# A change to a kernel

A Trainium2 kernel in raw Bass. Each change is traced through the code before it is run; then its result is given, and at the end why.

## The inputs

From the reference program:

~~~python
D_MODEL = 1024
BATCH = 1
SEQ = 256
DEPTH = 2
DEC_BATCH = 8
DEC_SEQ = 8
PAST_LEN = 2048
PAGE_SIZE = 128
A_HEADS = 8
A_HEAD = 64
A_WIDTH = A_HEADS * A_HEAD
LORA_W = 64
LORA_A = 64
LORA_G = 160
SHIFT_W = 3 * A_WIDTH + LORA_W + LORA_A + LORA_G
A_SPLITS = [A_WIDTH, 2 * A_WIDTH, 3 * A_WIDTH, 3 * A_WIDTH + LORA_W, 3 * A_WIDTH + LORA_W + LORA_A]
GN_EPS_A = 64e-5
B_HEADS = 8
B_DK = 64
B_DV = 128
B_QK = B_HEADS * B_DK
B_V = B_HEADS * B_DV
RET_W = 2 * B_QK + 2 * B_V
RET_CHUNK = 128
ROPE_BASE = 10000.0
GN_EPS_B = 1e-5
IN_W = SHIFT_W + RET_W + 2 * D_MODEL
D_FF = -(-8 * D_MODEL // (3 * 256)) * 256
RMS_EPS = 1e-6
kernel_name = 'hybrid_rwkv7_retention_decoder'
_drawn_inputs = setup_inputs
def setup_inputs(seed: int = 0) -> dict:
    key = jax.random.key(seed)
    ks = jax.random.split(key, 32)
    f32 = jnp.float32
    nrm = lambda k, shape, s: jax.random.normal(k, shape, f32) * s
    gain = lambda k, shape: 1.0 + 0.05 * jax.random.normal(k, shape, f32)
    return {
        'x_prompt': nrm(ks[0], (BATCH, SEQ, D_MODEL), 1.0),
        'x_sample': nrm(ks[1], (DEC_BATCH, DEC_SEQ, D_MODEL), 1.0),
        'state_wkv': nrm(ks[2], (DEPTH, DEC_BATCH, A_HEADS, A_HEAD, A_HEAD), 0.1),
        'state_ret': nrm(ks[3], (DEPTH, DEC_BATCH, B_HEADS, B_DK, B_DV), 0.1),
        'state_shift': nrm(ks[4], (DEPTH, DEC_BATCH, SHIFT_W), 1.0),
        'norm_mix_pre': gain(ks[5], (DEPTH, D_MODEL)),
        'w_in': nrm(ks[6], (DEPTH, D_MODEL, IN_W), D_MODEL ** -0.5),
        'mu_shift': jax.random.uniform(ks[7], (DEPTH, SHIFT_W), f32),
        'w0': jax.random.uniform(ks[8], (DEPTH, A_WIDTH), f32, -6.0, 0.0),
        'lora_w_up': nrm(ks[9], (DEPTH, LORA_W, A_WIDTH), 0.5 * LORA_W ** -0.5),
        'a0': nrm(ks[10], (DEPTH, A_WIDTH), 0.3),
        'lora_a_up': nrm(ks[11], (DEPTH, LORA_A, A_WIDTH), 0.5 * LORA_A ** -0.5),
        'lora_g_up': nrm(ks[12], (DEPTH, LORA_G, A_WIDTH), LORA_G ** -0.5),
        'k_k': 0.85 + 0.02 * jax.random.normal(ks[13], (DEPTH, A_WIDTH), f32),
        'k_a': gain(ks[14], (DEPTH, A_WIDTH)),
        'r_k': nrm(ks[15], (DEPTH, A_HEADS, A_HEAD), 0.1),
        'gn_a_gain': gain(ks[16], (DEPTH, A_WIDTH)),
        'gn_a_bias': nrm(ks[17], (DEPTH, A_WIDTH), 0.02),
        'w_out_a': nrm(ks[18], (DEPTH, A_WIDTH, D_MODEL), A_WIDTH ** -0.5),
        'gn_b_gain': gain(ks[19], (DEPTH, B_V)),
        'gn_b_bias': nrm(ks[20], (DEPTH, B_V), 0.02),
        'w_out_b': nrm(ks[21], (DEPTH, B_V, D_MODEL), B_V ** -0.5),
        'w_o': nrm(ks[22], (DEPTH, D_MODEL, D_MODEL), D_MODEL ** -0.5),
        'norm_mix_post': gain(ks[23], (DEPTH, D_MODEL)),
        'norm_ffn_pre': gain(ks[24], (DEPTH, D_MODEL)),
        'w_ffn_gate': nrm(ks[25], (DEPTH, D_MODEL, D_FF), D_MODEL ** -0.5),
        'w_ffn_up': nrm(ks[26], (DEPTH, D_MODEL, D_FF), D_MODEL ** -0.5),
        'w_ffn_down': nrm(ks[27], (DEPTH, D_FF, D_MODEL), D_FF ** -0.5),
        'norm_ffn_post': gain(ks[28], (DEPTH, D_MODEL)),
    }
def setup_inputs(seed=0):
    import zlib
    import numpy as np
    out = dict(_drawn_inputs(seed))
    spreads = {}
    factors = {'gn_a_bias': 3.285, 'gn_b_bias': 2.971}
    for name, (base, spread) in spreads.items():
        noise = np.random.default_rng([zlib.crc32(name.encode()), seed]).standard_normal(out[name].shape)
        drawn = base * np.exp(spread * noise) if base else spread * noise
        out[name] = __import__('jax').numpy.asarray(drawn.astype(out[name].dtype))
    for name, factor in factors.items():
        out[name] = (out[name] * factor).astype(out[name].dtype)
    return out
~~~

## The kernel

This version passes the check below. Parts that the changes do not touch are left out, as marked.

~~~python
import numpy as np
import concourse.bass as bass
from concourse import mybir
from concourse.alu_op_type import AluOpType as ALU
from contextlib import ExitStack
DEPTH, D, KT = 2, 1024, 8
TP, NSEQ, SEQ_S = 256, 8, 8
TS = NSEQ * SEQ_S
T = TP + TS
HP, C = 4, 64
NST = HP + 1
NCHUNK = TP // C
DFF = 2816
FK = DFF // 128
A_W, B_QK, B_V = 512, 512, 1024
SHIFT_W = 1824
ZA = 15
ZW = 1 + TP + NSEQ * (1 + SEQ_S)
T_ZA, T_QK, T_V, T_GATE, T_GAB = 0, 15, 23, 31, 39
T_WOA, T_WOB, T_WO, T_GU, T_DOWN, NT = 55, 59, 67, 75, 119, 141
G_WOA, G_WOB, G_WO, G_GU, G_DOWN, NG = 55, 63, 71, 79, 123, 131
RING, EARLY = 3, 6
# ... lines 23 to 33 left out
F_ID, F_BLK, F_PERM, F_ONES, F_I2, F_BD, F_SEQ, F_EPS, NFX = 0, 128, 256, 384, 512, 576, 578, 586, 589
# ... lines 35 to 41 left out
    + [("lora", i) for i in range(4, 8)] + [("za", 9), ("kk", 0)] + [("lora", i) for i in range(8, 12)] \
    + [("za", j) for j in range(10, 13)] + [("sum", 0)] + [("za", 13), ("za", 14)]
SAMPLE = NCHUNK
SEQ = [("w", 0), ("u", 0), ("ys", 0), ("w", 1), ("u", 1), ("ys", 1), ("as0", SAMPLE), ("w", 2), ("as1", SAMPLE), ("u", 2),
# ... lines 46 to 54 stand in the diff
EVAC_AT = {n: i + 1 for i, n in enumerate(EVAC)}
OPS_AFTER = {("u", SAMPLE): [("x0", SAMPLE)], ("y", SAMPLE): [("x1", SAMPLE)], ("s0", SAMPLE): [("x2", SAMPLE)],
             ("s1", SAMPLE): [("x3", SAMPLE)]}
OPS = [n for step in SEQ for n in OPS_AFTER.get(step, [])]
OPS_AT = {n: i + 1 for i, n in enumerate(OPS)}
def seq_place(name, c):
    if c == SAMPLE:
        return {"w": (3, 0), "u": (3, 256), "y": (2, 0)}[name]
# ... lines 63 to 69 stand in the diff
    ACT = mybir.ActivationFunctionType
    AX = mybir.AxisListType
    ctx = ExitStack()
    with ctx:
# ... lines 74 to 78 left out
        def at(name, kb, cols, dt=F32):
            assert kb * KB + cols * 4 <= 126 * KB
            return nc.alloc_sbuf_tensor_at(name, [128, cols], dt, offset=int(arena_base + kb * KB))
        w_raw = [sb(f"w_raw{i}", 1024) for i in range(RING)]
        w_hi = [sb(f"w_hi{i}", 1024, F32R) for i in range(RING)]
        w_lo = [sb(f"w_lo{i}", 1024, F32R) for i in range(RING)]
# ... lines 85 to 88 left out
        qk_raw = nc.alloc_sbuf_tensor_at("qk_raw", [128, 8 * T], F32, offset=int(ya_base))
        fx = sb("fx", NFX)
# ... lines 91 to 113 left out
        v_f = [at("v_f0", 109, T), at("v_f1", 110.25, T)]
        wu_s = at("wu_s", 98, 256)
        asr = at("asr", 36, 512)
        v_exp, u_exp = [at("v_exp0", 20, 512), at("v_exp1", 22, 512)], [at("u_exp0", 32, 512), at("u_exp1", 34, 512)]
# ... lines 118 to 126 stand in the diff
        kdk, kexp = at("kdk", 90, 256), at("kexp", 91, 1024)
        ret_tb = [at("ret_t0", 95, 512), at("ret_t1", 97, 512)]
        dmask = at("dmask", 109, R_DQ)
        q_bd, st0, st1, sts = at("q_bd", 119, 640), at("st0", 121.5, 512), at("st1", 123.5, 256), at("sts", 124.5, 128)
# ... lines 131 to 138 left out
        dense = [ctx.enter_context(nc.psum_tensor(f"dense{i}", [128, 512], F32)) for i in range(3)]
        core = [ctx.enter_context(nc.psum_tensor(f"core{i}", [128, 512], F32)) for i in range(5)]
# ... lines 141 to 143 left out
        class Signal:
            def __init__(self, name, per_layer, unit):
                self.sem = ctx.enter_context(nc.semaphore(name))
                self.per_layer, self.unit = per_layer, unit
            def __call__(self, layer, k):
                return self.sem, (layer * self.per_layer + k) * self.unit
        def many(n, *names, unit=1):
            return [Signal(name, n, unit) for name in names]
# ... lines 152 to 154 left out
        w_loaded = many(NT // RING, *(f"w_loaded{i}" for i in range(RING)), unit=16)
# ... lines 156 to 161 left out
        dve_step, = many(DVE_STEPS, "dve_step")
        dense_evac_a, = many(63, "dense_evac_a")
        dense_evac_v, = many(60, "dense_evac_v")
        (lora_loaded, shift_loaded, mask_loaded, trig_loaded, s0st_loaded, ret0_loaded,
         shift_stored, wkvs_stored, wkvp_stored, retp_stored) = many(
            1, "lora_loaded", "shift_loaded", "mask_loaded", "trig_loaded", "s0st_loaded",
            "ret0_loaded", "shift_stored", "wkvs_stored", "wkvp_stored", "retp_stored", unit=16)
        rcs_loaded, dmask_loaded = many(1, "rcs_loaded", "dmask_loaded", unit=16)
        rett_loaded = many(HP, "rett_loaded0", "rett_loaded1", unit=16)
        rets_stored = many(HP, "rets_stored0", "rets_stored1", unit=16)
# ... lines 172 to 184 left out
        kk_sum, kk_max, bonus_sum, mean_a, cent_a, var_a, log_a = many(
            HP, "kk_sum", "kk_max", "bonus_sum", "mean_a", "cent_a", "var_a", "log_a")
# ... lines 187 to 193 left out
        seq_done, = many(len(SEQ), "seq_done")
        seq_evac, = many(len(EVAC), "seq_evac")
        v_feat, v_turned, v_tok_ready = many(8, "v_feat", "v_turned", "v_tok_ready")
# ... lines 197 to 204 stand in the diff
            return low_made(layer, n + 1)
        def used(layer, n):
            if n >= T_DOWN:
# ... lines 208 to 223 left out
        def evacuated_by(layer, g):
            if T_V <= g < T_GATE:
# ... lines 226 to 229 left out
            return dense_evac_v(layer, sum(on_dve)) if on_dve[g] else dense_evac_a(layer, sum(not v for v in on_dve) - 8 * (g >= T_GATE))
        def c4(t):
            return t[:, 0:4 * T].rearrange("p (c t) -> p c t", c=4)
        def ch(t, c, lo=0, hi=T):
            return t[:, c * T + lo:c * T + hi]
# ... lines 235 to 248 left out
        def bc(ap, axis, n):
            shape = list(ap.shape)
            return ap.unsqueeze(axis).broadcast_to(shape[:axis] + [n] + shape[axis:])
        ident, blk, perm, ones = (fx[:, o:o + 128] for o in (F_ID, F_BLK, F_PERM, F_ONES))
        i2 = fx[:, F_I2:F_I2 + C]
# ... lines 254 to 258 left out
        def mask(o):
            return bc(mk[:, o:o + C], 1, 4)
# ... lines 261 to 272 left out
        before = [max([i for i in range(n) if rounds[i][2] == rounds[n][2]], default=-1) for n in range(len(rounds))]
# ... lines 274 to 278 left out
        def _(sp):
# ... lines 280 to 282 left out
            for n in range(DEPTH * NT):
                if n >= RING:
                    sp.wait_ge(*low_ready((n - RING) // NT, (n - RING) % NT))
                sp.dma_start(w_raw[n % RING][:, :], wts[n]).then_inc(w_loaded[n % RING].sem, 16)
# ... lines 287 to 290 left out
        def _(pool):
            def plus_one(t, s):
                return pool.tensor_tensor(pairs(t, s, C), pairs(t, s, C), bc(i2, 1, 4), ALU.add)
# ... lines 294 to 304 left out
        def _(act):
            act.dma_start(fx[:, :], fixed).then_inc(fixed_loaded, 16)
# ... lines 307 to 323 left out
            def high_all(upto):
                while made[0] <= min(upto, DEPTH * NT - 1):
                    n = made[0]
                    act.wait_ge(*w_loaded[n % RING](0, n // RING + 1))
                    if n >= RING:
                        act.wait_ge(*used((n - RING) // NT, (n - RING) % NT))
                    act.activation(w_hi[n % RING][:, :], w_raw[n % RING][:, :], ACT.Copy).then_inc(hi_ready.sem, 1)
                    made[0] += 1
            high_all(RING - 1)
            act.wait_ge(fixed_loaded, 16)
            act.wait_ge(x_summed.sem, 1)
            act.activation(root[:, :], core[0][:, 0:T], ACT.Ln, bias=fx[:, F_EPS:F_EPS + 1], scale=1.0 / D).then_inc(root_log, 1)
            act.wait_ge(root_log, 1)
            act.activation(root[:, :], root[:, :], ACT.Exp, scale=-0.5).then_inc(x_rooted.sem, 1)
            for layer in range(DEPTH):
# ... lines 339 to 342 left out
                def inverse_root(dst, src, scale, bias=0.0):
                    steps[0] += 1
                    tables(LN_EXP)
                    act.activation(dst, src, ACT.Ln, bias=bias, scale=scale).then_inc(act_step.sem, 1)
                    act.wait_ge(*act_step(layer, steps[0]))
                    return act.activation(dst, dst, ACT.Exp, scale=-0.5)
                def eps(i):
                    return fx[:, F_EPS + i:F_EPS + i + 1]
# ... lines 351 to 361 left out
                def za(j):
                    act.wait_ge(*finished(layer, j))
                    high(j + RING)
                    if j == 0:
                        act.wait_ge(*zpad_edge(layer, 1))
                    ps = dense[j % 3]
                    act.activation(zpad[:, j * ZW + 1:j * ZW + 1 + TP], ps[:, 0:TP], ACT.Copy)
                    act.activation(zpad[:, j * ZW + 1 + TP:(j + 1) * ZW].rearrange("p (s t) -> p s t", s=NSEQ)[:, :, 1:],
                                        ps[:, TP:T].rearrange("p (s t) -> p s t", s=NSEQ), ACT.Copy).then_inc(dense_evac_a.sem, 1)
                def lora_out(n):
# ... lines 372 to 379 left out
                    ps = core[n % 5][:, 0:T]
                    if i < 4:
                        ins = act.activation(ch(sig, i), ps, ACT.Sigmoid, bias=vec("w0", i))
                    elif i < 8:
                        ins = act.activation(ch(a_gate, i - 4), ps, ACT.Sigmoid, bias=vec("a0", i - 4))
                    else:
                        ins = act.activation(ch(g_a, i - 8), ps, ACT.Copy)
# ... lines 387 to 393 left out
                for what, i in ZPLAN:
                    if what != "sum":
                        {"za": za, "lora": lora_out, "kk": keys}[what](i)
                def qk(j):
                    act.wait_ge(*finished(layer, j))
                    high(j + RING)
                    act.activation(ch(qk_raw, j - T_QK), dense[j % 3][:, 0:T], ACT.Copy).then_inc(dense_evac_a.sem, 1)
# ... lines 401 to 414 left out
                for n, (name, lv, s) in enumerate(rounds):
                    if name in ("vt", "tok"):
                        act.wait_ge(*round_done(layer, n + 1))
                        if name == "vt":
                            act.activation(pairs(v_st, s, C), core[s][:, 0:256].rearrange("p (m c) -> p m c", m=4), ACT.Copy).then_inc(evac_s.sem, 1)
# ... lines 420 to 425 stand in the diff
                        high(j + RING)
                        if j >= T_V + 2:
                            act.wait_ge(*v_turned(layer, j - T_V - 1))
                        act.activation(v_f[j % 2][:, :], dense[j % 3][:, 0:T], ACT.Copy).then_inc(v_feat.sem, 1)
                    if j > T_V:
                        h = j - 1 - T_V
                        act.wait_ge(*v_turned(layer, h + 1))
                        vt = v_tok[:, :].rearrange("p (b c) -> p b c", b=3)
                        ps = core[4][:, 0:384].rearrange("p (b c) -> p b c", b=3)
# ... lines 435 to 441 stand in the diff
                act.wait_ge(*seq_evac(layer, EVAC_AT["y", SAMPLE]))
                act.dma_start(dmask[:, :], rconst[:, 0:R_DQ]).then_inc(dmask_loaded.sem, 16)
                act.wait_ge(*wkvp_stored(layer, 1))
                def gates(lo, hi):
                    for j in range(lo, hi):
                        act.wait_ge(*finished(layer, j))
                        high(j + RING)
                        t, f = (s_gate, ACT.Silu) if j < T_GAB else (s_ga, ACT.Sigmoid) if j < T_GAB + 8 else (s_gb, ACT.Sigmoid)
                        tables(SILU if j < T_GAB else SIGMOID)
                        act.activation(ch(t, (j - T_GATE) % 8), dense[j % 3][:, 0:T], f).then_inc(dense_evac_a.sem, 1)
                for what, i in TAIL:
                    if what == "gate" and i == 0:
                        gates(T_GATE, T_GATE + 1)
                    elif what == "s" and i == HP - 1:
                        act.wait_ge(*seq_evac(layer, EVAC_AT["s3", SAMPLE]))
                        act.dma_start(wkv_s[layer], s0_st[:, :]).then_inc(wkvs_stored.sem, 16)
                    elif what == "var":
                        tables(LN_EXP)
                        act.wait_ge(*var_a(layer, i + 1))
                        act.activation(ch(sq_a, i), core[TAIL_USES.index((what, i)) % 3][:, 0:T], ACT.Ln, bias=eps(1), scale=1.0 / C)\
                            .then_inc(log_a.sem, 1)
                act.wait_ge(*log_a(layer, HP))
                tables(LN_EXP)
                act.activation(sq_a[:, :], sq_a[:, :], ACT.Exp, scale=-0.5).then_inc(root_a.sem, 1)
                gates(T_GATE + 1, T_GATE + 3)
                act.wait_ge(*wkvs_stored(layer, 1))
                act.dma_start(ret0[:, :], ret_d[layer]).then_inc(ret0_loaded.sem, 16)
                nxt = T_GATE + 4
                gates(nxt - 1, nxt)
                def roots_b(hp):
                    tables(LN_EXP)
                    for par in range(2):
                        act.wait_ge(*var_b(layer, 2 * hp + par + 1))
# ... lines 475 to 495 left out
                for i in range(8):
                    if i % 2 == 0:
                        act.wait_ge(*yb_done(layer, i // 2 + 1))
                    act.activation(ch(h_hi, i), ch(o_b, i), ACT.Copy).then_inc(yb_high.sem, 1)
# ... lines 500 to 511 left out
                project_out(lambda c: T_WO + c + 2, lambda c: T_WO + c + RING, G_WO, "mix_post")
# ... lines 513 to 535 left out
                assert steps[0] == ACT_STEPS, steps
# ... lines 537 to 539 left out
        def _(dve):
            def low(layer, n):
                dve.wait_ge(*hi_ready(layer, n + 1))
                r = n % RING
                dve.tensor_tensor(w_lo[r][:, :], w_raw[r][:, :], w_hi[r][:, :].bitcast(F32), ALU.subtract).then_inc(low_made.sem, 1)
            for n in range(RING):
                low(0, n)
# ... lines 547 to 549 left out
            for layer in range(DEPTH):
                vec = vec_of(layer)
                steps = [0]
                def link(ins):
                    steps[0] += 1
                    ins.then_inc(dve_step.sem, 1)
                    dve.wait_ge(*dve_step(layer, steps[0]))
                def split(hi, lo, src):
                    link(dve.tensor_copy(hi, src))
                    return dve.tensor_tensor(lo, src, hi.bitcast(F32), ALU.subtract)
                def norm_add(k, added, lows, after=None):
                    for c in range(KT):
                        dve.wait_ge(*y_squared(layer, (k - 1) * KT + c + 1))
                        if c:
                            ins = dve.tensor_tensor(acc[:, :], ch(sq8, 0) if c == 1 else acc[:, :], ch(sq8, c), ALU.add)
# ... lines 565 to 572 left out
                    for i, (lo, hi) in enumerate(X_GROUPS):
# ... lines 574 to 576 left out
                        dve.tensor_tensor(xs, xs, y, ALU.add).then_inc(added.sem, 1)
# ... lines 578 to 603 left out
                def shifted(j):
# ... lines 605 to 611 left out
                    dve.scalar_tensor_tensor(ch(zs, j, TP, T).rearrange("p (s t) -> p s t", s=NSEQ), seqs(diff), vec("mu", j), seqs(z),
                        ALU.mult, ALU.add).then_inc(zs_ready.sem, 1)
# ... lines 614 to 634 left out
                for i in range(HP):
                    link(dve.tensor_scalar(ch(bonus, i), ch(a_gate, i), vec("k_a", i), one_minus_ka[:, i:i + 1], ALU.mult, ALU.add))
                link(dve.tensor_tensor(zk, zk, bonus[:, :], ALU.mult))
                low(layer, T_QK + 3)
# ... lines 639 to 643 left out
                link(dve.tensor_copy(chunk_decay[:, :].rearrange("p (h m) -> p h m", h=HP), pi4[:, :, C - 1:TP:C]))
                link(dve.tensor_copy(seq_decay[:, :].rearrange("p (h s) -> p h s", h=HP), pi4[:, :, TP + SEQ_S - 1:T:SEQ_S]))
                def both(out_of, a, b, last=True):
                    for lo, hi, s0, s1 in ((0, TP, 0, HP), (TP, T, HP, NST)):
                        u, v = (t[:, :, lo:hi].rearrange("p h (m c) -> p h m c", c=C) for t in (a, b))
                        ins = dve.tensor_tensor(out_of(s0, s1), u, v, ALU.mult)
                        if s0 == 0 or last:
                            link(ins)
# ... lines 652 to 659 left out
                low(layer, T_QK + 4)
                both(in_ar(1), c4(zr), pi4)
                low(layer, T_QK + 5)
                both(in_st(k_st), c4(zk), pn4, last=False).then_inc(k_ready.sem, 1)
                low(layer, T_QK + 6)
# ... lines 665 to 668 left out
                link(dve.scalar_tensor_tensor(kk[:, :], kk[:, :], KK_SCALE ** 0.5, tmp4[:, :], ALU.mult, ALU.mult))
                low(layer, T_QK + 7)
                both(in_ar(0), c4(kk), pp4)
                low(layer, T_V)
                link(dve.tensor_tensor(a_gate[:, :], kk[:, :], a_gate[:, :], ALU.mult))
                both(in_st(b_st), c4(a_gate), pn4, last=False).then_inc(b_ready.sem, 1)
                for n in (1, 2):
                    low(layer, T_V + n)
                dve.wait_ge(*b_ready(layer, 1))
                for n, (name, lv, s) in enumerate(rounds):
# ... lines 679 to 684 left out
                    def masked(dst, src, m):
                        return dve.tensor_tensor(pairs(dst, s, C), src, mask(m), ALU.mult)
# ... lines 687 to 689 left out
                    elif name == "kt":
                        masked(makt, a_part, kind(s, M_STRT))
                        masked(mrk, r_part, kind(s, M_INC)).then_inc(evac_v.sem, 1)
                    elif name == "m":
                        masked(x_sq, p64, M_X1).then_inc(x_masked.sem, 1)
                        masked(m_sq, p64, kind(s, M_STR)).then_inc(evac_v.sem, 1)
                    elif name == "e":
# ... lines 697 to 703 left out
                def pv64(what, c):
                    b, o = seq_place(what, c)
                    return core[b][:, o:o + 256].rearrange("p (m c) -> p m c", m=4)
                def make(name):
                    h = int(name[1])
                    seqs = bc(fx[:, F_SEQ:F_SEQ + NSEQ], 2, C)
                    dve.tensor_tensor(v_exp[h % 2][:, :].rearrange("p (s c) -> p s c", s=NSEQ),
                                      bc(pairs(v_st, HP, C)[:, h, :], 1, NSEQ), seqs, ALU.mult)
                    return dve.tensor_tensor(u_exp[h % 2][:, :].rearrange("p (s c) -> p s c", s=NSEQ),
                                             bc(h4(wu_s)[:, h, :], 1, NSEQ), seqs, ALU.mult)
                def make_after(step):
                    for name, c in OPS_AFTER.get(step, []):
                        make(name).then_inc(seq_ops.sem, 1)
                def after_step(step):
                    name, c = step
                    dve.wait_ge(*seq_done(layer, SEQ_AT[step]))
# ... lines 720 to 722 left out
                    elif name == "u":
# ... lines 724 to 726 left out
                    elif name == "ys":
                        decay = bc(chunk_decay[:, :].rearrange("p (h m) -> p h m", h=HP)[:, :, c], 2, C)
                        if c:
                            link(dve.tensor_tensor(h4(s_st), h4(s_st), pv64("s", c), ALU.add))
# ... lines 731 to 734 left out
                    elif name == "as3":
                        dve.tensor_copy(asr[:, :], core[2][:, :]).then_inc(seq_evac.sem, 1)
                    elif name == "y":
                        dve.tensor_tensor(c4(y_a)[:, :, TP:T], pv64("y", c), ar_of(h4(asr, 128), 1), ALU.add).then_inc(seq_evac.sem, 1)
                    elif name in ("s0", "s1", "s2", "s3"):
                        h = int(name[1])
                        st = s0_st[:, h * 512:(h + 1) * 512]
                        link(dve.tensor_tensor(st, st, core[3 + h % 2][:, :], ALU.add))
# ... lines 743 to 773 stand in the diff
                    dve.wait_ge(*qbd_ready(layer, hp + 1))
                make_qbd(0)
                def finish_ya():
                    dve.wait_ge(*root_a(layer, 1))
                    for i in range(HP):
                        y = ch(y_a, i)
                        link(dve.scalar_tensor_tensor(y, y, vec("gna_g", i), ch(sq_a, i), ALU.mult, ALU.mult))
                        link(dve.scalar_tensor_tensor(y, y, vec("gna_b", i), ch(bonus, i), ALU.add, ALU.add))
                        link(dve.tensor_tensor(y, y, ch(g_a, i), ALU.mult))
                        split(ch(ya_hi, i), ch(ya_lo, i), y).then_inc(ya_ready.sem, 1)
                    dve.wait_ge(*ya_ready(layer, HP))
                def finish_yb(hp):
                    dve.wait_ge(*root_b(layer, hp + 1))
                    for i in (2 * hp, 2 * hp + 1):
                        o = ch(o_b, i)
                        link(dve.scalar_tensor_tensor(o, o, vec("gnb_g", i), ch(sq_b, i), ALU.mult, ALU.mult))
                        if i == 0:
                            dve.wait_ge(*evacuated_by(layer, T_GATE + 7))
                        ins = dve.scalar_tensor_tensor(o, o, vec("gnb_b", i), ch(s_gate, i), ALU.add, ALU.mult)
# ... lines 793 to 795 left out
                for hp in range(HP):
                    d3 = dmask[:, 0:2048].rearrange("p (h i) -> p h i", h=8)[:, 2 * hp:2 * hp + 2, :]
                    dve.wait_ge(*scores(layer, hp + 1))
                    link(dve.tensor_tensor(st0[:, :].rearrange("p (a i) -> p a i", a=2), core[0][:, :].rearrange("p (a i) -> p a i", a=2), d3, ALU.mult))
                    link(dve.tensor_tensor(st1[:, :].rearrange("p (a i) -> p a i", a=2), core[1][:, 0:256].rearrange("p (a i) -> p a i", a=2),
                       d3[:, :, 0:128], ALU.mult))
                    link(dve.tensor_tensor(sts[0:64, :], core[1][0:64, 256:384], dmask[0:64, R_DS + 128 * hp:R_DS + 128 * (hp + 1)], ALU.mult))
                    dk = rc_small[:, R_DK - R_DQ:R_KE - R_DQ].rearrange("p (b h) -> p b h", b=2)[:, :, 2 * hp:2 * hp + 2]
                    link(dve.tensor_tensor(kdk[:, :].rearrange("p (b a d) -> p b a d", b=2, a=2),
                       core[2][:, 0:256].rearrange("p (b a d) -> p b a d", b=2, a=2), bc(dk, 3, C), ALU.mult))
                    ke = rc_small[0:64, R_KE - R_DQ:].rearrange("p (s h) -> p s h", s=NSEQ)[:, :, 2 * hp:2 * hp + 2]
                    dve.tensor_tensor(kexp[0:64, :].rearrange("p (s a d) -> p s a d", s=NSEQ, a=2),
                       bc(core[2][0:64, 256:384].rearrange("p (a d) -> p a d", a=2), 1, NSEQ), bc(ke, 3, C), ALU.mult).then_inc(scored.sem, 1)
                    dve.wait_ge(*scored(layer, hp + 1))
                    fill = T_GATE + 7 + 5 * hp
                    if hp == 0:
                        low(layer, T_GATE + 6)
                    low(layer, fill)
# ... lines 814 to 817 left out
                    low(layer, fill + 1)
                    dve.wait_ge(*mixed(layer, hp + 1))
                    for par in range(2):
                        h = 2 * hp + par
                        link(dve.tensor_copy(ch(o_b, h, 0, TP), core[3 + par][:, 0:TP]))
                        link(dve.tensor_tensor(ch(o_b, h, TP, T), core[2][:, par * TS:(par + 1) * TS], rc_small[:, h * TS:(h + 1) * TS], ALU.mult))
                        dve.tensor_tensor(ch(o_b, h, TP, T), ch(o_b, h, TP, T), core[3 + par][:, TP:T], ALU.add).then_inc(mixed_evac.sem, 1)
# ... lines 825 to 827 left out
                    low(layer, fill + 2)
                    low(layer, fill + 3)
                    dve.wait_ge(*ret_upd(layer, hp + 1))
                    link(dve.tensor_copy(retp[:, 128 * hp:128 * (hp + 1)], core[0][:, 0:128]))
                    for par in range(2):
                        dve.wait_ge(*rett_loaded[par](layer, hp + 1))
                        dve.scalar_tensor_tensor(ret_tb[par][:, :], ret_tb[par][:, :], GAMMA8[2 * hp + par], core[1 + par][:, :], ALU.mult, ALU.add).then_inc(ret_upd_evac.sem, 1)
                        dve.wait_ge(*ret_upd_evac(layer, 2 * hp + par + 1))
                    for i in (2 * hp, 2 * hp + 1):
                        dve.wait_ge(*mean_b(layer, i + 1))
                        link(dve.scalar_tensor_tensor(ch(o_b, i), core[3 + i % 2][:, 0:T], -1.0 / 128, ch(o_b, i), ALU.mult, ALU.add))
                        dve.tensor_tensor(ch(sq_b, i), ch(o_b, i), ch(o_b, i), ALU.mult).then_inc(cent_b.sem, 1)
                    low(layer, fill + 4)
# ... lines 841 to 843 left out
                for g in range(G_WOA, G_WOB):
# ... lines 845 to 847 left out
                    if g % 2 == 0:
                        low(layer, T_WOA + RING + (g - G_WOA) // 2)
                    if g % 2 == 0:
                        for _ in range(3 if done < 6 else 2):
                            if done < 8:
                                dve.wait_ge(*yb_high(layer, done + 1))
                                dve.tensor_tensor(ch(h_lo, done), ch(o_b, done), ch(h_hi, done).bitcast(F32), ALU.subtract).then_inc(yb_ready.sem, 1)
# ... lines 855 to 857 left out
                for c in range(8):
# ... lines 859 to 862 left out
                    link(dve.tensor_tensor(tmp1[:, :], tmp1[:, :], ch(s_ga, c), ALU.add))
                    split(ch(m_hi, c), ch(m_lo, c), tmp1[:, :]).then_inc(m_ready.sem, 1)
                    low(layer, T_WOB + RING + c)
                    dve.wait_ge(*m_ready(layer, c + 1))
# ... lines 867 to 870 left out
                norm_add(1, x_mixed, lambda c: [(layer, T_WO + RING + c)], after=ffn_low)
                for n in range(RING, EARLY):
                    low(layer, T_GU + n)
                dve.wait_ge(*x_rooted(layer, 2))
                for q in range(FK // 2):
# ... lines 876 to 879 left out
                    for i in range(2):
# ... lines 881 to 884 left out
                        link(dve.tensor_tensor(up_g[i][:, :], up_g[i][:, :], silu_g[i][:, :], ALU.mult))
                        split(ch(f_hi, c), ch(f_lo, c), up_g[i][:, :]).then_inc(f_ready.sem, 1)
                        low(layer, T_GU + 4 * q + EARLY + i)
                    low(layer, T_GU + 4 * q + EARLY + 2)
                    low(layer, T_GU + 4 * q + EARLY + 3)
# ... lines 890 to 897 left out
                assert steps[0] == DVE_STEPS, steps
        @block.tensor
        def _(pe):
# ... lines 901 to 906 left out
            for layer in range(DEPTH):
                def mm(out, lhsT, rhs, start=True, stop=True):
                    return pe.matmul(out, lhsT, rhs, start=start, stop=stop)
# ... lines 910 to 933 left out
                def norm_sum(k):
                    pe.wait_ge(*squares(layer, k))
                    mm(core[0][:, 0:T], ones, acc[:, :]).then_inc(sum_done.sem, 1)
# ... lines 937 to 958 left out
                def lora_mm(n):
# ... lines 960 to 964 left out
                    ps, c = core[n % 5][:, 0:T], (i % 4) * 128
# ... lines 966 to 973 left out
                for what, i in ZPLAN:
# ... lines 975 to 979 left out
                    elif what == "sum":
                        pe.wait_ge(*kk_sq(layer, 1))
                        pe.wait_ge(*lora_evac(layer, 12))
                        for i in range(HP):
                            mm(core[i][:, 0:T], blk, ch(tmp4, i)).then_inc(kk_sum.sem, 1)
# ... lines 985 to 987 left out
                for i in range(HP):
                    pe.wait_ge(*bonus_in(layer, i + 1))
                    mm(core[i][:, 0:T], blk, ch(bonus, i)).then_inc(bonus_sum.sem, 1)
# ... lines 991 to 995 left out
                for n, (name, lv, s) in enumerate(rounds):
# ... lines 997 to 1002 left out
                    elif lv == 0 and name in ("e", "dt"):
                        pe.wait_ge(*(xt_plus if name == "e" else x_plus)(layer, s + 1))
                    for m in range(4):
                        b128 = slice((4 * s + m) * 128, (4 * s + m + 1) * 128)
                        b64 = slice((4 * s + m) * C, (4 * s + m + 1) * C)
                        ps = core[s][:, m * 128:(m + 1) * 128]
# ... lines 1009 to 1011 left out
                        elif name == "mt":
                            ins = halves(ps, b_st[:, b64], ar[:, b128])
                        elif name == "kt":
                            ins = halves(ps, k_st[:, b64], ar[:, b128])
                        elif name == "tok":
                            halves(ps[:, 0:C], k_st[:, b64], i2)
                            ins = halves(ps[:, C:2 * C], b_st[:, b64], i2)
                        elif name == "m":
                            ins = halves(ps64, ar[:, b128][:, 0:C], b_st[:, b64])
                        elif name == "e":
                            ins = halves(ps64, m_sq[:, b64], xt[:, b64])
                        elif name == "dt":
# ... lines 1024 to 1048 left out
                for name, c in SEQ:
# ... lines 1050 to 1052 left out
                    def out(what, h):
                        b, o = seq_place(what, c)
# ... lines 1055 to 1067 left out
                    elif name == "w":
                        if c == SAMPLE:
                            evac("as3", c)
                        elif c:
                            evac("state", c - 1)
                        for h in range(HP):
                            if c == SAMPLE:
                                halves(out("w", h), asr[:, h * 128:h * 128 + C], i2, True, False)
                            elif c:
# ... lines 1077 to 1079 left out
                    elif name == "u":
# ... lines 1081 to 1084 left out
                    elif name in ("ys", "y"):
                        evac("u", c)
                        if name == "ys" and c:
                            evac("ys", c - 1)
# ... lines 1089 to 1094 left out
                        if name == "ys":
# ... lines 1096 to 1114 left out
                for what, i in TAIL:
                    if what == "s":
                        sample_state(i)
                        continue
                    if what == "gate":
                        plain(T_GATE + i, T_GATE + i)
                        continue
# ... lines 1122 to 1132 stand in the diff
                        mm(ps, blk, ch(sq_a, i)).then_inc(var_a.sem, 1)
                nxt = T_GATE + 4
                plain(nxt - 1, nxt - 1)
                pe.wait_ge(*log_a(layer, HP))
                def fill(n, at):
                    for j in range(at, at + n):
                        plain(j, j)
                    return at + n
                def variances(hp):
                    for par in range(2):
                        pe.wait_ge(*cent_b(layer, 2 * hp + par + 1))
                        mm(core[3 + par][:, 0:T], ones, ch(sq_b, 2 * hp + par)).then_inc(var_b.sem, 1)
                for hp in range(HP):
                    k = ch(k_rot, hp)
                    q3 = q_bd[:, :].rearrange("p (a t) -> p a t", a=2)
                    pe.wait_ge(*qbd_ready(layer, hp + 1))
                    if hp:
                        pe.wait_ge(*ret_upd_evac(layer, 2 * hp))
                    mm(core[0][:, :].rearrange("p (a t) -> p a t", a=2), k[:, 0:128], q3[:, :, 0:TP])
                    mm(core[1][:, 0:256].rearrange("p (a t) -> p a t", a=2), k[:, 128:TP], q3[:, :, 128:TP])
                    mm(core[1][0:64, 256:384].rearrange("p (a t) -> p a t", a=2), k[:, TP:T], q3[:, :, TP:T])
# ... lines 1154 to 1164 left out
                    for par in range(2):
                        h, ps = 2 * hp + par, core[3 + par]
                        v0, v1, v2 = (v_tok[:, b * 1024 + h * 128:b * 1024 + (h + 1) * 128] for b in range(3))
                        mm(ps[:, 0:TP], v0, st0[:, par * TP:(par + 1) * TP], True, False)
                        mm(ps[:, 128:TP], v1, st1[:, par * 128:(par + 1) * 128], False, True)
                        mm(ps[:, TP:T], v2[0:64, :], sts[0:64, par * TS:(par + 1) * TS])
                    c3 = core[2][:, 0:128].rearrange("p (a t) -> p a t", a=2)
                    for s in range(NSEQ):
                        toks = slice(s * SEQ_S, (s + 1) * SEQ_S)
                        ins = mm(c3[:, :, toks], ret0[:, (hp * NSEQ + s) * 128:(hp * NSEQ + s + 1) * 128],
                                 q3[:, :, TP + s * SEQ_S:TP + (s + 1) * SEQ_S])
# ... lines 1176 to 1178 left out
                    for par in range(2):
                        h = 2 * hp + par
                        v0, v1, v2 = (v_tok[:, b * 1024 + h * 128:b * 1024 + (h + 1) * 128] for b in range(3))
                        ps = core[0][:, par * C:(par + 1) * C]
                        mm(ps, v0, kdk[:, par * C:(par + 1) * C], True, False)
                        mm(ps, v1, kdk[:, 128 + par * C:128 + (par + 1) * C], False, True)
                        ins = mm(core[1 + par][:, :].rearrange("p (s d) -> p s d", s=NSEQ), v2[0:64, :],
                                 kexp[0:64, :].rearrange("p (s a d) -> p s a d", s=NSEQ, a=2)[:, :, par, :])
                    ins.then_inc(ret_upd.sem, 1)
                    for par in range(2):
                        mm(core[3 + par][:, 0:T], ones, ch(o_b, 2 * hp + par)).then_inc(mean_b.sem, 1)
# ... lines 1190 to 1197 left out
                opening(T_WOB, G_WOB, yb_ready, 0)
                for c in range(RING, 8):
                    plain(T_WOB + c, G_WOB + c)
                for c in range(8):
                    plain(T_WO + c, G_WO + c, ready=(m_ready, 0) if c == 0 else None, act=(m_hi, m_lo))
                norm_sum(1)
                def cycle(n, g, k0, last, act, ready=None):
                    pe.wait_ge(*low_ready(layer, T_GU + n))
                    for ph, one in enumerate((0, 2, 1, 3)):
                        if k0 == 0:
                            open_bank(g + one)
                        for k in range(k0, k0 + 2):
                            if ready and ph == 0:
                                pe.wait_ge(*ready(layer, k))
                            for m, (w, which) in enumerate(parts(T_GU + n, 4 * (k - k0) + one)):
                                ins = mm(bank(g + one)[:, 0:T], w, ch(act[which], k), k == 0 and m == 0, k == last and m == 2)
# ... lines 1214 to 1228 left out
def constants():
# ... lines 1230 to 1239 left out
    fixed[:, F_BD:F_BD + 2] = head[:, None] == np.arange(2)
# ... lines 1241 to 1262 left out
    trig = np.concatenate([np.cos(ang), sign * np.sin(ang)], 1).astype(f)
# ... lines 1264 to 1275 left out
def layout(v):
# ... lines 1277 to 1306 left out
    fixed, rm, trig, rc = constants()
# ... lines 1308 to 1317 left out
def unlayout(o):
# ... lines 1319 to 1324 left out
    low, k, r, v = sh[:, :, :SHIFT_W - 3 * A_W], sh[:, :, 384:896], sh[:, :, 896:1408], sh[:, :, 1408:]
# ... lines 1326 to 1338 left out
~~~

## The check

Each version is built for the chip and then run in the instruction-level simulator with its race detector on. The run must end, and the outputs must be finite and agree with the reference within bounds. A version can fail by a data race, a semaphore race, a deadlock, NaN or inf, wrong values, a read of memory that it has not written, or a refusal by the build. The simulator fills memory that was never written with NaN and refuses most reads of bytes that still belong to an earlier tile.

## Change 1, to the kernel above

~~~diff
--- before.py
+++ after.py
@@ -46,9 +46,9 @@
        ("as2", SAMPLE), ("ys", 2), ("as3", SAMPLE), ("w", 3), ("w", SAMPLE), ("u", 3), ("u", SAMPLE), ("ys", 3), ("y", SAMPLE),
        ("s0", SAMPLE), ("s1", SAMPLE), ("s2", SAMPLE), ("s3", SAMPLE)]
 VALUES_AFTER = [("w", 0), ("u", 0), ("ys", 0), ("w", 1), ("u", 1), ("w", 2), ("u", 2), ("w", 3)]
-TAIL = [("s", 0), ("rot", 0), ("rot", 1), ("s", 1), ("rot", 2), ("mean", 0), ("s", 2), ("mean", 1), ("mean", 2), ("gate", 0),
-        ("s", 3), ("mean", 3), ("rot", 3), ("var", 0), ("rot", 4), ("var", 1), ("var", 2), ("gate", 1), ("var", 3), ("rot", 5),
-        ("rot", 6), ("rot", 7), ("gate", 2)]
+TAIL = [("s", 0), ("mean", 0), ("mean", 1), ("gate", 0), ("s", 1), ("mean", 2), ("mean", 3), ("s", 2), ("gate", 1), ("s", 3),
+        ("var", 0), ("var", 1), ("gate", 2), ("var", 2), ("var", 3)]
+ROTATE_AFTER = [("ys", 0), ("w", 1), ("u", 1), ("w", 2), ("u", 2), ("w", 3), ("u", 3), ("ys", 3)]
 TAIL_USES = [n for n in TAIL if n[0] not in ("s", "gate")]
 SEQ_AT = {n: i + 1 for i, n in enumerate(SEQ)}
 EVAC = [q for n in SEQ if n[0] not in ("as0", "as1", "as2") for q in ([("state", n[1]), n] if n[0] == "ys" else [n])]
@@ -63,7 +63,7 @@
     return {"w": (0, 0), "u": (0, 256), "y": (1, 0), "s": (1, 256)}[name]
 FILL = (2, 2, 1)
 N_ROUNDS = 5 * NST + HP * 14 + 5
-ACT_STEPS, DVE_STEPS = 13, 220
+ACT_STEPS, DVE_STEPS = 13, 236
 def program(nc, x_t, wts, pvec, lora, shift0, fixed, rmask, trig, rconst, wkv_st, ret_d, ret_t,
             y_t, wkv_p, wkv_s, ret_p, ret_s, shift_o):
     F32, F32R = mybir.dt.float32, mybir.dt.float32r
@@ -118,9 +118,10 @@
         y_a, sq_a = at("y_a", 70, 1280), at("sq_a", 75, 1280)
         ret0 = at("ret0", 20, 4096)
         rc_small = at("rc_small", 3.75, NRC - R_DQ)
-        k_rot, q_rot = at("k_rot", 10, 1280), at("q_rot", 15, 1280)
-        cos_sin = at("cos_sin", 0, 2 * T)
-        rot_tmp = at("rot_tmp", 2.5, T)
+        qk_rot = at("qk_rot", 10, 8 * T)
+        q_rot, k_rot = at("q_rot", 10, 1280), at("k_rot", 15, 1280)
+        cos_sin = at("cos_sin", 113.75, 2 * T)
+        rot_tmp = at("rot_tmp", 116.25, T)
         v_tok = at("v_tok", 38, 3072)
         retp = at("retp", 36, 512)
         s_ga, s_gb, s_gate = at("s_ga", 50, 2560), at("s_gb", 60, 2560), at("s_gate", 80, 2560)
@@ -197,8 +198,9 @@
         act_step, = many(ACT_STEPS, "act_step")
         seq_ops, = many(len(OPS), "seq_ops")
         qbd_ready, scores, scored, mixed, ret_upd = many(HP, "qbd_ready", "scores", "scored", "mixed", "ret_upd")
-        swap_done, rotated, mean_b, cent_b, var_b, yb_high, yb_ready, m_ready = many(
-            8, "swap_done", "rotated", "mean_b", "cent_b", "var_b", "yb_high", "yb_ready", "m_ready")
+        qk_swapped, = many(4, "qk_swapped", unit=16)
+        mean_b, cent_b, var_b, yb_high, yb_ready, m_ready = many(
+            8, "mean_b", "cent_b", "var_b", "yb_high", "yb_ready", "m_ready")
         root_b, yb_done = many(HP, "root_b", "yb_done")
         f_ready, silu_ready = many(FK, "f_ready", "silu_ready")
         def low_ready(layer, n):
@@ -420,6 +422,10 @@
                         else:
                             act.activation(pairs(tok, s, 128), core[s][:, :].rearrange("p (m c) -> p m c", m=4), ACT.Copy).then_inc(evac_s.sem, 1)
                 act.wait_ge(*round_evac(layer, N_ROUNDS))
+                act.dma_start(cos_sin[:, :], trig).then_inc(trig_loaded.sem, 16)
+                for i in range(4):
+                    to, of = 32 * i, 32 * (i ^ 1)
+                    act.dma_start(qk_rot[to:to + 32, :], qk_raw[of:of + 32, :]).then_inc(qk_swapped.sem, 16)
                 for j in range(T_V, T_GATE + 1):
                     if j < T_GATE:
                         act.wait_ge(*finished(layer, j))
@@ -435,7 +441,6 @@
                         act.activation(vt[:, 0:2, h * 128:(h + 1) * 128], ps[:, 0:2, :], ACT.Copy)
                         act.activation(vt[0:64, 2, h * 128:(h + 1) * 128], ps[0:64, 2, :], ACT.Copy).then_inc(v_tok_ready.sem, 1)
                 act.wait_ge(*seq_evac(layer, EVAC_AT["u", SAMPLE]))
-                act.dma_start(cos_sin[:, :], trig).then_inc(trig_loaded.sem, 16)
                 act.dma_start(rc_small[:, :], rconst[:, R_DQ:NRC]).then_inc(rcs_loaded.sem, 16)
                 act.wait_ge(*seq_evac(layer, EVAC_AT["state", NCHUNK - 1]))
                 act.dma_start(wkv_p[layer], s_st[:, :]).then_inc(wkvp_stored.sem, 16)
@@ -743,31 +748,32 @@
                         s3 = st.rearrange("p (s c) -> p s c", s=NSEQ)
                         dve.tensor_tensor(s3, s3, bc(seq_decay[:, h * NSEQ:(h + 1) * NSEQ], 2, C), ALU.mult).then_inc(seq_evac.sem, 1)
                     make_after(step)
+                def rotate(i):
+                    if i == 0:
+                        dve.wait_ge(*trig_loaded(layer, 1))
+                        dve.wait_ge(*qk_swapped(layer, 4))
+                    link(dve.tensor_tensor(ch(qk_rot, i), ch(qk_rot, i), cos_sin[:, T:2 * T], ALU.mult))
+                    link(dve.tensor_tensor(rot_tmp[:, :], ch(qk_raw, i), cos_sin[:, 0:T], ALU.mult))
+                    link(dve.tensor_tensor(ch(qk_rot, i), ch(qk_rot, i), rot_tmp[:, :], ALU.add))
                 for step in SEQ[:-HP]:
                     after_step(step)
+                    if step in ROTATE_AFTER:
+                        rotate(ROTATE_AFTER.index(step))
                     if step in VALUES_AFTER[1:]:
                         low(layer, T_V + RING + VALUES_AFTER.index(step) - 1)
                     if step == ("u", NCHUNK - 1):
                         low(layer, T_GATE + 2)
-                dve.wait_ge(*trig_loaded(layer, 1))
                 for what, i in TAIL:
                     if what == "s":
                         after_step((f"s{i}", SAMPLE))
-                    elif what == "rot":
-                        ps = core[TAIL_USES.index((what, i)) % 3][:, 0:T]
-                        dst = ch(q_rot if i < 4 else k_rot, i % 4)
-                        dve.tensor_tensor(dst, ch(qk_raw, i), cos_sin[:, 0:T], ALU.mult)
-                        dve.wait_ge(*swap_done(layer, i + 1))
-                        link(dve.tensor_tensor(rot_tmp[:, :], ps, cos_sin[:, T:2 * T], ALU.mult))
-                        dve.tensor_tensor(dst, dst, rot_tmp[:, :], ALU.add).then_inc(rotated.sem, 1)
-                        dve.wait_ge(*rotated(layer, i + 1))
                     elif what == "mean":
                         ps = core[TAIL_USES.index((what, i)) % 3][:, 0:T]
                         dve.wait_ge(*mean_a(layer, i + 1))
                         link(dve.scalar_tensor_tensor(ch(y_a, i), ps, -1.0 / C, ch(y_a, i), ALU.mult, ALU.add))
                         dve.tensor_tensor(ch(sq_a, i), ch(y_a, i), ch(y_a, i), ALU.mult).then_inc(cent_a.sem, 1)
-                    if (what, i) in (("mean", 3), ("rot", 5), ("rot", 7)):
-                        low(layer, T_GATE + RING + {3: 0, 5: 1, 7: 2}[i])
+                    if (what, i) in (("mean", 3), ("s", 3)):
+                        low(layer, T_GATE + RING + (what == "s"))
+                low(layer, T_GATE + RING + 2)
                 def make_qbd(hp):
                     q3 = q_bd[:, :].rearrange("p (a t) -> p a t", a=2)
                     dve.tensor_tensor(q3, bc(ch(q_rot, hp), 1, 2), bc(fx[:, F_BD:F_BD + 2], 2, T), ALU.mult).then_inc(qbd_ready.sem, 1)
@@ -1122,11 +1128,9 @@
                     use = TAIL_USES.index((what, i))
                     if use >= 3:
                         before_what, before_i = TAIL_USES[use - 3]
-                        pe.wait_ge(*{"rot": rotated, "mean": cent_a, "var": log_a}[before_what](layer, before_i + 1))
+                        pe.wait_ge(*{"mean": cent_a, "var": log_a}[before_what](layer, before_i + 1))
                     ps = core[use % 3][:, 0:T]
-                    if what == "rot":
-                        mm(ps, perm, ch(qk_raw, i)).then_inc(swap_done.sem, 1)
-                    elif what == "mean":
+                    if what == "mean":
                         mm(ps, blk, ch(y_a, i)).then_inc(mean_a.sem, 1)
                     else:
                         pe.wait_ge(*cent_a(layer, i + 1))
~~~

### Trace

1. The diff, hunk by hunk.
 - `TAIL` loses every `rot` and is reordered. `ROTATE_AFTER` is new. `TAIL_USES` shrinks to 8 entries on core[0..2].
 - `DVE_STEPS` goes from 220 to 236.
 - `qk_rot` is at 10 KB (2560 columns). `q_rot` and `k_rot` exchange places inside it. `cos_sin` moves from 0 to 113.75, `rot_tmp` from 2.5 to 116.25.
 - `swap_done` and `rotated` go; `qk_swapped` (4 per layer, unit 16) comes.
 - ACT issues the trig load earlier, plus four partition-block DMAs from `qk_raw` into `qk_rot`.
 - DVE gets `rotate(i)` inside the SEQ loop, and the `low` calls of the tail move.
 - PE loses the `perm` matmul and the `rot` wait.

2. Space and names. T = 320, so `qk_rot` takes 10240 bytes, 10 to 20 KB. `q_rot` is 10 to 15 (chunks 0 to 3) and `k_rot` 15 to 20 (chunks 4 to 7). The old code used `q_rot if i < 4 else k_rot`, so chunk i of `qk_rot` lands under the right name. `cos_sin` ends at 116.25 and `rot_tmp` at 117.5, below 126.

3. Do the new addresses meet `dmask` at 109? The kernel reads `dmask[:, 0:2048]` and more columns from `R_DS`. The 2048 columns alone reach 117 KB, so they cover `cos_sin` and part of `rot_tmp`. Its load follows `act.wait_ge(*seq_evac(layer, EVAC_AT["y", SAMPLE]))`. The last rotation, `rotate(7)`, follows `after_step(("ys", 3))`, the step before `("y", SAMPLE)`. Each rotation ends in `link`, which waits for completion, so DVE issues the y evacuation after the last read of `cos_sin`. Closed. `v_f` ends at 111.5, short of 113.75.

4. Other tenants of 10 to 20 and of 113.75 to 117.5 during SEQ. The printed buffers there are `v_exp` from 20, `u_exp` from 32, `asr` from 36, `v_tok` from 38, `v_f` and `q_bd` at 119; none overlaps. Lines 91 to 113 hold further `at` allocations and are left out. Whether one of them is read in SEQ cannot be settled here. The writes follow `round_evac(layer, N_ROUNDS)`, after the round temporaries end.

5. The swap DMAs. For i = 0, 1, 2, 3 the destination rows start at 0, 32, 64, 96 and the sources at 32, 0, 96, 64. All 128 rows of `qk_rot` are written before DVE reads them. Shapes agree, [32, 2560] both sides, SBUF to SBUF, same dtype. The DMA takes its partitions from dim 0, as the DMA page of the Trainium skill demands.

6. Are the `qk_raw` copies complete before the DMA reads them? All `qk` copies precede the rounds loop on ACT, since that loop's printed body only handles `vt` and `tok`. ACT then increments `evac_s` on later activations. The final round wait is either that signal or one downstream of the bank reuse; the exact definition is left out. ACT is strict FIFO with engine-attached completion increments, so a later increment covers the earlier copies. No conflict shows.

7. Semaphore counts. Four DMAs raise `qk_swapped` by 64 per layer. `qk_swapped(layer, 4)` waits 64, then 128. The DMA page warns that partial sums of several in-flight DMAs prove nothing; this wait takes the whole total, and layer 1's DMAs are issued long after layer 0's wait. `trig_loaded` is 16, then 32. Closed.

8. Arithmetic of `rotate`: swapped times `cos_sin[:, T:2 * T]`, raw times `cos_sin[:, 0:T]`, then the sum. The old code had the same factors with the `perm` product. `trig` stores cos and `sign * np.sin(ang)`. Whether `perm` swaps 32-row halves is left out; with heads of 64 rows, exchanging 32-row halves is consistent with a signed sine. All three operations are linked: eight rotations give 24 links against 8, so 220 + 16 = 236. Closed.

9. Consumers. `make_qbd(0)` reads `q_rot` after the links. PE reads `k_rot` after `qbd_ready`, which DVE raises later than all rotations. `finish_ya` overwrites the memory of `qk_raw` only after the rotations and after DVE waited on all four swaps. The removed signals have no surviving printed wait.

10. PSUM in the new tail. Uses: mean0 core0, mean1 core1, mean2 core2, mean3 core0, var0 core1, var1 core2, var2 core0, var3 core1. The waits are mean3 on `cent_a` 1, var0 on 2, var1 on 3, var2 on 4, var3 on `log_a` 1. Each names the reader of the previous use. Sample states use core[3] and core[4]. No bank clash among the tail uses.

11. Does mean0 read a finished `y_a`? It reads `ch(y_a, 0)`, whose last 64 columns come from DVE's `("y", SAMPLE)` evacuation. Before, mean0 stood after `s1`, whose operand `x1` is made after that evacuation. Now only `s0` precedes it, and `x0` is made after `("u", SAMPLE)`, which is earlier. The printed mean branch has no wait. By the printed lines this is an exposure.

12. Can an unseen wait cover it? In the old tail `rot 1` wrote core[1] before `s1`, and core[1] had held the results of `("ys", 3)`. DVE evacuates those after `("u", SAMPLE)`, so `x0` did not cover them. The passing code must therefore have a further wait in lines 1096 to 1114 or in `sample_state`. It covers at least `("ys", 3)`; whether it goes on to `("y", SAMPLE)` is not printed. One wait on the last evacuation would cover core[0..2] and `y_a` together.

13. Deadlock with the moved lows. After mean3 DVE needs hi of tile 34, which ACT makes in `gates(T_GATE)`; PE finishes gate 0 after mean1 and tile 31 already has its low part. After s3 DVE waits for hi of 35, made in `gates(T_GATE + 1, ...)` after all four logs. Those need var products from PE, which need only `cent_a` 1 to 4, already done, and `log_a` 1. PE's s3 needs `x3`, made after s1. Gates 1 and 2 use lows 32 and 33, made during SEQ. ACT's wait on the s3 evacuation is met before DVE's low(35). Then hi of 36 follows from gate 2. No cycle.

14. SEQ-time waits. Both loads that `rotate(0)` waits for are issued by ACT before its value loop and need nothing from DVE beyond the completed rounds. No cycle.

15. Weighing. Counts, aliases with `dmask`, bank reuse and the weight ring close. The riskiest new access is mean0's read of `y_a` immediately after `s0`; no printed line closes it, though an unseen wait must exist nearby for core[1]. Next come unseen allocations under 10 to 20 KB and 113.75 KB. The forecast is a pass; the main alternative is a data race on `y_a`.

Verdict before the run: it passes the check (chance of passing: 66 in 100).

### Result

The version read memory that it had not written, or went out of bounds.

~~~text
RuntimeError: Attempt to read data for sbuf tensor q_rot_95 (id: 74) accessed memory that's potentially conflicting with
  - qk_rot_94 (line 81, 
~~~

## Trying a fix

The message refuses a read of `q_rot_95` (id 74) because its bytes conflict with `qk_rot_94`; the rest is cut. Line 81 is the allocation in `at`. The change allocates `qk_rot` at 10 KB, then `q_rot` and `k_rot` as further tensors at 10 and 15 KB. The four swap DMAs and `rotate` write only `qk_rot`. Nothing writes `q_rot` before `make_qbd(0)` reads `ch(q_rot, 0)`, so those bytes still belong to `qk_rot`. The allocation line for `q_rot, k_rot` set this off. PE's `ch(k_rot, hp)` has the same slip. A repair must let writers and readers share one tensor. Making both names slices of `qk_rot` does this once for every reader, including left-out ones, and keeps the four DMAs.

~~~diff
--- before.py
+++ after.py
@@ -120,5 +120,5 @@
         rc_small = at("rc_small", 3.75, NRC - R_DQ)
         qk_rot = at("qk_rot", 10, 8 * T)
-        q_rot, k_rot = at("q_rot", 10, 1280), at("k_rot", 15, 1280)
+        q_rot, k_rot = qk_rot[:, 0:4 * T], qk_rot[:, 4 * T:8 * T]
         cos_sin = at("cos_sin", 113.75, 2 * T)
         rot_tmp = at("rot_tmp", 116.25, T)
~~~

Both slices keep their addresses, 10 and 15 KB, and `ch` slices them as it slices other access patterns, so every read now names the tensor that was written. No count or space total moves. The main risk is a left-out line that needs a tensor handle for `q_rot` or `k_rot`. A race or wrong value after `make_qbd(0)`, or in the second layer, could also have been hidden. Neither shows in printed lines, so a pass is likely. Chance of passing: 88 in 100.

The patched version passed the check.

The run confirms that sharing one tensor ends the refusal and that no hidden fault fails the check; the patched version was not run on a chip. The patch only quiets the check: addresses, instructions and order stay the same, and nothing is given up. The `k_rot` half was not tested alone. "write only `qk_rot`" is false of `rotate`, which also writes `rot_tmp`. "including left-out ones" guesses at unseen readers. "Nothing writes `q_rot`" rests on the printed lines and on the message, since parts of the kernel are left out.

## Why change 1 failed

The deciding rule stands in the text of the check: most reads of bytes that still belong to an earlier tile are refused. The message, which sets `q_rot_95` against `qk_rot_94`, shows that the bytes belong to a tensor and that an equal address is not enough. Before the change the rotations wrote `ch(q_rot if i < 4 else k_rot, i % 4)`, so writer and reader shared a name.

By the printed lines a chip would read the rotated data: the reads go to the addresses that were written, the wait on `qk_swapped` orders the swap DMAs before the rotations, `link` orders DVE's rotations before `make_qbd`, and `qbd_ready` orders PE's read. Only the checker objects.

The trace in hindsight. Step 2 went wrong. It says chunk i of `qk_rot` "lands under the right name", which settles the address and assumes that equal addresses suffice. Step 9 then traced the consumers by time alone, never by name.

Step 4 is also incomplete: it lists tenants but omits the two aliases inside 10 to 20 KB.

Steps 11 and 15 left the read of `y_a` by `mean0` as an open risk. The patched version touches neither `TAIL` nor any wait, so it keeps the same order, and it passed the check; the simulator found no fault there. Step 15's forecast of a pass was wrong, and so was its ranking: the fault lay in printed aliases that it does not list. Step 12's inference of an unseen wait is consistent with that, though the wait itself is not printed.

To carry over. When a change lays one allocation over others at the same offset, list for each name who writes it and who reads it; in this simulator, most reads under one name of bytes that still belong to another are refused even if the bytes and their order are right.
